# A change to a kernel

A Trainium2 kernel in raw Bass for eight cores. Each change is traced through the code before it is run; then its result is given, and at the end why.

## The inputs

From the reference program:

~~~python
D_MODEL = 1024
BATCH = 1
SEQ = 1024
DEPTH = 2
DEC_BATCH = 8
DEC_SEQ = 4
PAST_LEN = 4096
PAGE_SIZE = 128
D_CONV_A = D_MODEL // 2
D_CONV_B = D_MODEL // 2
CONV_A_WIDTH = 31
CONV_B_WIDTH = 3
N_HEADS = 8
Q_LORA = 384
KV_LORA = 256
QK_NOPE = 128
QK_ROPE = 64
V_DIM = 128
ROPE_THETA = 10000.0
SM_SCALE = (QK_NOPE + QK_ROPE) ** -0.5
Q_BLOCK = 128
D_FF = -(-8 * D_MODEL // (3 * 256)) * 256
N_CONV_LAYERS = (DEPTH + 1) // 2
N_MLA_LAYERS = DEPTH // 2
RMS_EPS = 1e-6
LN_EPS = 1e-5
kernel_name = "hybrid_conformer_shortconv_mla_decoder_step"
~~~

The reference program's inputs, by name, type and shape, before any split over the cores:

~~~text
x_prompt: float32 [1, 1024, 1024]
x_sample: float32 [8, 4, 1024]
state_conv_a: float32 [1, 8, 30, 512]
state_conv_b: float32 [1, 8, 2, 512]
cache_kv_latent: float32 [1, 320, 128, 256]
cache_k_rope: float32 [1, 320, 128, 64]
page_table: int32 [8, 32]
mix_pre_gain: float32 [2, 1024]
mix_post_gain: float32 [2, 1024]
ffn_pre_gain: float32 [2, 1024]
ffn_post_gain: float32 [2, 1024]
w_ffn_gate: float32 [2, 1024, 2816]
w_ffn_up: float32 [2, 1024, 2816]
w_ffn_down: float32 [2, 2816, 1024]
w_in_conv: float32 [1, 1024, 2560]
conv_a_w: float32 [1, 31, 512]
conv_a_b: float32 [1, 512]
ln_a_gain: float32 [1, 512]
ln_a_bias: float32 [1, 512]
conv_b_w: float32 [1, 3, 512]
w_out_conv: float32 [1, 1024, 1024]
w_in_mla: float32 [1, 1024, 704]
q_norm_gain: float32 [1, 384]
w_uq: float32 [1, 384, 1536]
kv_norm_gain: float32 [1, 256]
w_uk: float32 [1, 256, 8, 128]
w_uv: float32 [1, 256, 8, 128]
w_o_mla: float32 [1, 1024, 1024]
~~~

## The kernel

This version passes the check below. Parts that the changes do not touch are left out, as marked.

~~~python
from contextlib import ExitStack
import numpy as np
import concourse.bass as bass
from concourse import mybir
F32 = mybir.dt.float32
F32R = mybir.dt.float32r
I32 = mybir.dt.int32
U32 = mybir.dt.uint32
ALU = mybir.AluOpType
ACT = mybir.ActivationFunctionType
AX_X = mybir.AxisListType.X
CORES = 8
STATE_STORES, LATENT_STORES, OUT_STORES = 4, 4, 2
P = 128
SEQ = 1024
DEC_BATCH, DEC_SEQ = 1, 4
SAMPLE = DEC_BATCH * DEC_SEQ
TOKENS = SEQ + SAMPLE
OWN = SEQ // CORES
OWN_TOKENS = OWN + SAMPLE
OWN_FIRST = CORES - 1
GROUPS = 3
GW = 344
ALL_GROUPS = [slice(g * GW, min((g + 1) * GW, TOKENS)) for g in range(GROUPS)]
# ... lines 25 to 29 left out
CC = CHAN // P
TAPS_A, TAPS_B = 31, 3
PAD_A, PAD_B = TAPS_A - 1, TAPS_B - 1
# ... lines 33 to 35 left out
QT = SEQ // P
# ... lines 37 to 43 left out
ROW_CONV_B = 64
# ... lines 45 to 49 left out
PARAM_ROWS = ROW_KVN + LC
TAP_ROWS = TAPS_A * CC
# ... lines 52 to 62 left out
class Norm:
    POOL_SHARE = 3
    def __init__(self, nc, ctx, c, tag, units, space=None, total=None, ready=None, folds=0):
# ... lines 66 to 68 left out
        squares, self.rstd = space or [ctx.enter_context(nc.sbuf_tensor(f"norm_{n}_{tag}", [P, size], F32))[:]
                                       for n, size in (("squares", 2 * half), ("rstd", c.gw))]
        self.squares = [squares[:, j * half:(j + 1) * half].rearrange("p (k n) -> p k n", n=c.gw) for j in range(2)]
        self.total = total or ctx.enter_context(nc.psum_tensor(f"total_{tag}", [P, c.gw], F32))
# ... lines 73 to 117 left out
    def fold(self, dve, u):
        n = self.c.widths[self.units[u][0]]
        (first, rest), chunks = self.squares, self.units[u][3]
        for i in range(self.folds):
# ... lines 122 to 127 left out
            dve.tensor_tensor(first[:, 0:chunks, 0:n], first[:, 0:chunks, 0:n], rest[:, 0:chunks, 0:n], ALU.add).then_inc(self.folded, 1)
    def sum(self, pe, u):
# ... lines 130 to 138 left out
        for k, x in enumerate(chunks):
            mm = pe.matmul(self.total[:, 0:n], self.c.ones[:], x, start=(k == 0), stop=(k == len(chunks) - 1))
        mm.then_inc(self.summed, 1)
    def root(self, act, u, *free):
# ... lines 143 to 146 left out
        act.activation(self.rstd[:, 0:n], self.total[:, 0:n], ACT.Sqrt, bias=self.c.eps[:, 0:1],
# ... lines 148 to 153 left out
    def scale(self, dve, u, between=lambda: None):
# ... lines 155 to 160 left out
        if col is None:
            at, rstd = c.groups[g], self.rstd[:, 0:n].unsqueeze(1).to_broadcast([P, chunks, n])
            dve.tensor_tensor(dst[:, 0:chunks, at], src[:, 0:chunks, at], rstd, ALU.mult).then_inc(self.scaled, 1)
            return
        for k in range(chunks):
            ins = dve.scalar_tensor_tensor(out=dst[:, k, c.groups[g]], in0=src[:, k, c.groups[g]], scalar=c.param[:, col + k:col + k + 1],
                                           in1=self.rstd[:, 0:n], op0=ALU.mult, op1=ALU.mult)
# ... lines 168 to 176 left out
    def share(self, eng, u, part):
# ... lines 178 to 181 left out
        if kind == "post":
            eng.wait_ge(self.scaled, u + 1)
            eng.tensor_tensor(c.y[:, a:b, at], c.y[:, a:b, at], dst[:, a:b, at], ALU.add).then_inc((self.residual_pool, self.residual_dve)[part], 1)
# ... lines 185 to 204 left out
class Stream:
# ... lines 206 to 219 left out
    def fold(self, pool, n):
        if self.gains(n) is not None:
# ... lines 222 to 224 left out
            pool.tensor_tensor(self.c.raw[r][:], self.c.raw[r][:], gain, ALU.mult).then_inc(self.folded, 1)
# ... lines 226 to 266 left out
def load_stage(nc, c, t):
    XRING, LEAD, DIAGONALS = 5, 2, 4
    with ExitStack() as ctx:
# ... lines 270 to 274 left out
        SQUARES = 4
# ... lines 276 to 330 left out
        def _(act):
            def square(i):
                if i == QT:
                    act.wait_ge(tail_landed, 16)
                    out, src, total = squares[i % SQUARES][0:SAMPLE], tail_rows[:], square_sum[0:SAMPLE, QT:QT + 1]
                else:
                    act.wait_ge(landed[i % XRING], 16 * (i // XRING + 1))
                    out, src, total = squares[i % SQUARES], rows[:, i % XRING, :], square_sum[:, i:i + 1]
                if i >= SQUARES:
                    act.wait_ge(squared, i - SQUARES + 1)
                act.activation(out, src, ACT.Square, accum_out=total).then_inc(squared, 1)
# ... lines 342 to 348 left out
            def high(i):
                if i == QT:
                    act.wait_ge(small_turned, 1)
                    act.copy(c.hi[:, :, SEQ:TOKENS], sample_columns(NORMED_SAMPLE)).then_inc(hi_set, 1)
# ... lines 353 to 369 left out
        def _(pool):
# ... lines 371 to 374 left out
            for i in range(QT):
# ... lines 376 to 378 left out
                pool.tensor_tensor(gained[i % 2], rows[:, i % XRING, :], gain, ALU.mult).then_inc(gained_set, 1)
# ... lines 380 to 382 left out
            pool.tensor_tensor(gained_tail, tail_rows[:], gain[0:SAMPLE], ALU.mult).then_inc(gained_set, 1)
        @block.vector
        def _(dve):
            def invert(i):
# ... lines 387 to 391 left out
                    dve.wait_ge(normed, 2 * (i - DIAGONALS) + 2)
                dve.tensor_scalar(out[:], c.ident[0:p, 0:p], rstd[0:p, i:i + 1], None, ALU.mult).then_inc(diagonal_set, 1)
            def keep(i):
                dve.wait_ge(turned, 2 * i + 1)
                dve.tensor_copy(c.y[:, 0:4, i * P:(i + 1) * P], plain_bank[0][:].rearrange("p (k n) -> p k n", k=4)).then_inc(kept[0], 1)
            def low(i):
                for half in range(2):
                    at = c.hi[:, 4 * half:4 * half + 4, i * P:(i + 1) * P]
                    dve.wait_ge(hi_set, 2 * i + half + 1)
                    dve.tensor_tensor(c.lo[:, 4 * half:4 * half + 4, i * P:(i + 1) * P],
                                      normed_bank[2 * (i % 2) + half][:].rearrange("p (k n) -> p k n", k=4), at.bitcast(F32),
                                      ALU.subtract).then_inc(lo_set, 1)
            dve.wait_ge(ident_landed, 16)
            for i in range(-LEAD, QT):
                if i + LEAD <= QT:
                    invert(i + LEAD)
                if i >= 0:
                    keep(i)
                    low(i)
            dve.wait_ge(small_turned, 1)
            dve.tensor_copy(c.param[:], param_bank[:, 0:PARAM_ROWS + TAP_ROWS]).then_inc(small_kept, 1)
            dve.wait_ge(hi_set, 2 * QT + 1)
            dve.tensor_copy(c.y[:, :, SEQ:TOKENS], sample_columns(0)).then_inc(small_kept, 1)
            dve.tensor_copy(c.state[:], small_bank[:, STATES:STATES + CC * ST].rearrange("p (k n) -> p k n", k=CC)).then_inc(small_kept, 1)
            dve.tensor_tensor(c.lo[:, :, SEQ:TOKENS], sample_columns(NORMED_SAMPLE), c.hi[:, :, SEQ:TOKENS].bitcast(F32),
                              ALU.subtract).then_inc(lo_set, 1)
        @block.tensor
        def _(pe):
            def turn(i):
                pe.wait_ge(landed[i % XRING], 16 * (i // XRING + 1))
                for half in range(2):
                    if i:
                        pe.wait_ge(kept[half], i)
                    for k in range(4):
                        mm = pe.transpose(plain_bank[half][:, k * P:(k + 1) * P], rows[:, i % XRING, (4 * half + k) * P:(4 * half + k + 1) * P], c.ident[:])
                    mm.then_inc(turned, 1)
            def turn_scaled(i):
                pe.wait_ge(diagonal_set, i + 1)
                pe.wait_ge(gained_set, i + 1)
                for half in range(2):
                    if i >= 2:
                        pe.wait_ge(lo_set, 2 * (i - 2) + half + 1)
                    for k in range(4):
                        mm = pe.matmul(normed_bank[2 * (i % 2) + half][:, k * P:(k + 1) * P], gained[i % 2][:, (4 * half + k) * P:(4 * half + k + 1) * P],
                                       diagonal[i % DIAGONALS][:], start=True, stop=True)
                    mm.then_inc(normed, 1)
            pe.wait_ge(ident_landed, 16)
            turn(0)
            turn_scaled(0)
            for i in range(1, QT):
                turn(i)
                turn_scaled(i)
            pe.wait_ge(small_landed, 16 * 13)
            pe.transpose(param_bank[:, 0:PARAM_ROWS], param_rows[:], c.ident[0:PARAM_ROWS, 0:PARAM_ROWS])
            pe.transpose(param_bank[:, PARAM_ROWS:PARAM_ROWS + TAP_ROWS], tap_rows[:], c.ident[0:TAP_ROWS, 0:TAP_ROWS])
            for k in range(CC):
                at = STATES + k * ST
                pe.transpose(small_bank[:, at:at + PAD_A], state_a[:, k * P:(k + 1) * P], c.ident[0:PAD_A, 0:PAD_A])
                pe.transpose(small_bank[:, at + PAD_A:at + ST], state_b[:, k * P:(k + 1) * P], c.ident[0:PAD_B, 0:PAD_B])
            for k in range(DC):
                pe.transpose(small_bank[:, k * SAMPLE:(k + 1) * SAMPLE], tail_rows[:, k * P:(k + 1) * P], c.ident[0:SAMPLE, 0:SAMPLE])
            pe.wait_ge(diagonal_set, QT + 1)
            pe.wait_ge(gained_set, QT + 1)
            for k in range(DC):
                at = NORMED_SAMPLE + k * SAMPLE
                mm = pe.matmul(small_bank[:, at:at + SAMPLE], gained_tail[:, k * P:(k + 1) * P], tail_diagonal[:], start=True, stop=True)
            mm.then_inc(small_turned, 1)
def conv_stage(nc, c, t):
    mix = c.acc
    with ExitStack() as ctx:
        sb = lambda n, s, d=F32: ctx.enter_context(nc.sbuf_tensor(n, s, d))
        sem = lambda n: nc.alloc_semaphore(n)
        ps = lambda n, s: ctx.enter_context(nc.psum_tensor(n, s, F32))
        gates = sb("gates", [P, 4, TOKENS])
        sig, val = [gates[:, j, :] for j in (0, 1)], [gates[:, j, :] for j in (2, 3)]
        cg, bi, bg = (gates[:, j, :] for j in range(3))
        apad = sb("a_prompt", [P, CC, PAD_A + SEQ])
        apad_s, zpad_s = sb("a_sample", [P, CC, PAD_A + DEC_SEQ]), sb("z_sample", [P, CC, PAD_B + DEC_SEQ])
        zpad = [sb("z_prompt", [P, PAD_B + SEQ])[:], gates[:, 3, 0:PAD_B + SEQ]]
        flat = apad[:].rearrange("p k n -> p (k n)")
# ... lines 472 to 479 stand in the diff
        pads_set, tails_kept, chunk_added = sem("pads_set"), sem("tails_kept"), sem("chunk_added")
        early_set, early_added, sample_multiplied, sample_summed = (sem(n) for n in ("early_tap_set", "early_tap_added", "sample_taps_set", "sample_taps_summed"))
        early_hi, silu_done = sem("first_mix_hi"), sem("ln_silu_done")
        SHARES = ((0, Norm.POOL_SHARE), (Norm.POOL_SHARE, DC))
        def early_low(eng, part):
            a, b = SHARES[part]
            eng.wait_ge(early_hi, part + 1)
            eng.tensor_tensor(c.lo[:, a:b, c.groups[0]], mix[:, a:b, c.groups[0]], c.hi[:, a:b, c.groups[0]].bitcast(F32), ALU.subtract)
        summed, mean_set, centred, squared, summed2, root_set, rstd_set, scaled = (sem(f"ln_{n}") for n in (
            "summed", "mean_set", "centred", "squared", "summed_squares", "root_set", "rstd_set", "scaled"))
        stream = Stream(nc, c, "conv", conv_and_out_views(t), lambda n: n % RAW if n < CONV_BLOCKS else OUT_SLOT[n - CONV_BLOCKS], first=RAW)
        block = ctx.enter_context(nc.Block())
        AHEAD = CONV_BLOCKS + 2
        place = {what: n for n, what in enumerate(CONV_SEQ)}
        LN_SUMS, LN_SQUARES = place[C_GATE, CC - 1], place[B_IN, CC - 1]
        chunk_sum = mix[:, DC - 1, :]
        sample_taps = chunk_sum[:, 0:CC * DEC_SEQ * TAPS_A].rearrange("p (k s w) -> p k s w", k=CC, s=DEC_SEQ)
        PER_BLOCK = 3
        EARLY_TAPS, EARLY_FROM = (0, 6, 9, 12), (0, 3, 5, 8)
        early = {}
        for i in range(CC):
            for w in range(EARLY_TAPS[i]):
                early.setdefault(EARLY_FROM[i] + w // PER_BLOCK, []).append((i, w))
        early_order = sum((early[n] for n in sorted(early)), [])
        early_scratch = [mix[:, CC + 1 + j, 0:SEQ] for j in range(2)]
        CUT = EARLY_TAPS[CC - 1] + (TAPS_A - EARLY_TAPS[CC - 1]) // 2
        def early_adds(i, w):
            return sum(v > 0 for _, v in early_order[:early_order.index((i, w))])
        def taps_by_dve(i, w=TAPS_A):
            return sum(TAPS_A - EARLY_TAPS[x] for x in range(i)) + w - EARLY_TAPS[i]
        def wait_taken(eng, what):
            eng.wait_ge(taken, GROUPS * (place[what] + 1))
        @block.sync
        def _(sp):
            for n in range(RAW, AHEAD):
                stream.load(sp, n)
        @block.tensor
        def _(pe):
            def sum_squares(pe, g):
                pe.wait_ge(squared, g + 1)
                for k in range(CC):
                    mm = pe.matmul(sum_bank[g][:, 0:c.widths[g]], c.ones[:], squares[g % 2][:, k, 0:c.widths[g]], start=(k == 0), stop=(k == CC - 1))
                mm.then_inc(summed2, 1)
            for n in range(CONV_BLOCKS):
                if n == LN_SUMS:
                    for g in range(GROUPS):
                        pe.wait_ge(chunk_added, CC - 1)
                        if g:
                            pe.wait_ge(mean_set, g)
                        pe.matmul(total[:, 0:c.widths[g]], c.ones[:], chunk_sum[:, c.groups[g]], start=True, stop=True).then_inc(summed, 1)
                stream.wait(pe, n)
                for g in range(GROUPS):
                    if n >= 2:
                        pe.wait_ge(taken, GROUPS * (n - 2) + g + 1)
                    stream.product(pe, bank[n % 2][g][:, 0:c.widths[g]], n, c, g).then_inc(done, 1)
                    if (n, g) == (LN_SUMS, 1):
                        sum_squares(pe, 0)
                        pe.wait_ge(mean_set, GROUPS)
                        sum_squares(pe, 1)
                    if (n, g) == (LN_SQUARES, 0):
                        pe.wait_ge(root_set, 1)
                        sum_squares(pe, 2)
        @block.scalar
        def _(act):
            def take(n):
                s, i = CONV_SEQ[n]
                if s in (A_GATE, A_VAL) and i >= 2:
                    act.wait_ge(glu_done, 2 * (i - 1))
                if (s, i) == (C_GATE, 0):
                    act.wait_ge(glu_done, 2 * CC)
                if s in (C_GATE, B_IN) and i:
                    act.wait_ge(z_done, 2 * i)
                if s == B_GATE and i:
                    act.wait_ge(b_done, GROUPS * i)
                dst = {A_GATE: sig[i % 2], A_VAL: val[i % 2], C_GATE: cg, B_IN: bi, B_GATE: bg}[s]
                for g in range(GROUPS):
                    if (n, g) == (LN_SUMS, 0):
                        square(0)
                        square(1)
                    if (n, g) == (LN_SUMS, 2):
# ... lines 560 to 567 left out
                    if n == CONV_BLOCKS - 1 and g == GROUPS - 1:
                        split_first()
                    act.wait_ge(done, GROUPS * n + g + 1)
                    act.activation(dst[:, c.groups[g]], bank[n % 2][g][:, 0:c.widths[g]], ACT.Sigmoid if s == A_GATE else ACT.Copy).then_inc(taken, 1)
            def square(g):
# ... lines 573 to 575 left out
                act.activation(squares[g % 2][:, :, 0:c.widths[g]], mix[:, 0:CC, c.groups[g]], ACT.Square).then_inc(squared, 1)
            def root(g):
                act.wait_ge(summed2, g + 1)
                act.activation(rstd[g][:, 0:c.widths[g]], sum_bank[g][:, 0:c.widths[g]], ACT.Sqrt, bias=c.eps[:, 1:2], scale=1.0 / CHAN).then_inc(root_set, 1)
            def silu(g):
                act.wait_ge(scaled, g + 1)
                for k in range(CC):
                    act.activation(mix[:, k, c.groups[g]], mix[:, k, c.groups[g]], ACT.Silu, bias=c.param[:, ROW_LN_B + k:ROW_LN_B + k + 1],
                                   scale=c.param[:, ROW_LN_G + k:ROW_LN_G + k + 1]).then_inc(silu_done, 1)
            def split_first():
                act.wait_ge(done, GROUPS * (CONV_BLOCKS - 1) + 1)
                act.wait_ge(silu_done, CC)
                for a, b in SHARES:
                    if b > CC:
                        act.wait_ge(b_done, GROUPS * (CC - 1) + 1)
                    act.copy(c.hi[:, a:b, c.groups[0]], mix[:, a:b, c.groups[0]]).then_inc(early_hi, 1)
            def early_tap(i, w):
                act.wait_ge(glu_done, 2 * i + 2)
                wcol = c.param[:, PARAM_ROWS + w * CC + i:PARAM_ROWS + w * CC + i + 1]
                if w == 0:
                    act.activation(mix[:, i, 0:SEQ], apad[:, i, 0:SEQ], ACT.Identity, bias=c.param[:, ROW_BIAS_A + i:ROW_BIAS_A + i + 1],
                                   scale=wcol).then_inc(early_set, 1)
                else:
                    m = early_adds(i, w)
                    if m >= 2:
                        act.wait_ge(early_added, m - 1)
                    act.activation(early_scratch[m % 2], apad[:, i, w:w + SEQ], ACT.Copy, scale=wcol).then_inc(early_set, 1)
            for n in range(CONV_BLOCKS):
                take(n)
                for i, w in early.get(n, []):
                    early_tap(i, w)
                if RAW <= n + RAW < AHEAD:
                    stream.high(act, n + RAW, done, GROUPS * n + GROUPS)
                if n == LN_SQUARES:
                    silu(2)
        @block.gpsimd
        def _(pool):
            pool.memset(apad[:, :, 0:PAD_A], 0.0).then_inc(pads_set, 1)
            pool.memset(zpad[0][:, 0:PAD_B], 0.0).then_inc(pads_set, 1)
            pool.tensor_copy(apad_s[:, :, 0:PAD_A], c.state[:, :, 0:PAD_A]).then_inc(pads_set, 1)
            pool.tensor_copy(zpad_s[:, :, 0:PAD_B], c.state[:, :, PAD_A:PAD_A + PAD_B]).then_inc(pads_set, 1)
            for n, (s, i) in enumerate(CONV_SEQ):
                if s == A_VAL:
                    wait_taken(pool, (A_VAL, i))
                    pool.tensor_tensor(apad[:, i, PAD_A:], val[i % 2][:, 0:SEQ], sig[i % 2][:, 0:SEQ], ALU.mult).then_inc(glu_done, 1)
                    pool.tensor_tensor(apad_s[:, i, PAD_A:], val[i % 2][:, SEQ:TOKENS], sig[i % 2][:, SEQ:TOKENS], ALU.mult).then_inc(glu_done, 1)
                if (s, i) == (C_GATE, 0):
                    pool.wait_ge(glu_done, 2 * CC)
                    pool.wait_ge(pads_set, 4)
                    pool.tensor_copy(c.tails[:, :, 0:PAD_A], apad[:, :, SEQ:SEQ + PAD_A]).then_inc(tails_kept, 1)
                    pool.tensor_copy(c.tails[:, :, PAD_A:2 * PAD_A], apad_s[:, :, DEC_SEQ:]).then_inc(tails_kept, 1)
                    pool.memset(zpad[1][:, 0:PAD_B], 0.0).then_inc(pads_set, 1)
                    for x in range(DEC_SEQ):
                        pool.tensor_tensor(sample_taps[:, :, x, :], apad_s[:, :, x:x + TAPS_A],
                                           c.param[:, PARAM_ROWS:PARAM_ROWS + TAP_ROWS].rearrange("p (w k) -> p k w", k=CC),
                                           ALU.mult).then_inc(sample_multiplied, 1)
                if (s, i) in ((C_GATE, 1), (C_GATE, 2)):
                    if i > 1:
                        pool.wait_ge(chunk_added, i - 1)
                    pool.wait_ge(tap, taps_by_dve(i))
                    pool.wait_ge(sample_summed, 2)
                    pool.tensor_tensor(chunk_sum, mix[:, 0, :] if i == 1 else chunk_sum, mix[:, i, :], ALU.add).then_inc(chunk_added, 1)
                for x, w in early.get(n, []):
                    if w:
                        m = early_adds(x, w)
                        pool.wait_ge(early_set, early_order.index((x, w)) + 1)
                        pool.wait_ge(early_added, m)
                        pool.tensor_tensor(mix[:, x, 0:SEQ], mix[:, x, 0:SEQ], early_scratch[m % 2], ALU.add).then_inc(early_added, 1)
                if s == B_IN:
                    wait_taken(pool, (B_IN, i))
                    if i >= 2:
                        pool.wait_ge(b_done, GROUPS * (i - 1))
                        pool.wait_ge(tails_kept, 2 * i)
                    pool.tensor_tensor(zpad[i % 2][:, PAD_B:], cg[:, 0:SEQ], bi[:, 0:SEQ], ALU.mult).then_inc(z_done, 1)
                    pool.tensor_tensor(zpad_s[:, i, PAD_B:], cg[:, SEQ:TOKENS], bi[:, SEQ:TOKENS], ALU.mult).then_inc(z_done, 1)
                    pool.wait_ge(z_done, 2 * i + 2)
                    o = 2 * PAD_A
                    pool.tensor_copy(c.tails[:, i, o:o + PAD_B], zpad[i % 2][:, SEQ:SEQ + PAD_B]).then_inc(tails_kept, 1)
                    pool.tensor_copy(c.tails[:, i, o + PAD_B:o + 2 * PAD_B], zpad_s[:, i, DEC_SEQ:]).then_inc(tails_kept, 1)
                if n + RAW < AHEAD:
                    stream.low(pool, n + RAW)
            early_low(pool, 0)
# ... lines 658 to 675 stand in the diff
                dve.tensor_reduce(out, sample_taps, AX_X, ALU.add).then_inc(sample_summed, 1)
                dve.wait_ge(sample_summed, 1)
                bias = c.param[:, ROW_BIAS_A:ROW_BIAS_A + CC].unsqueeze(2).to_broadcast([P, CC, DEC_SEQ])
                dve.tensor_tensor(out, out, bias, ALU.add).then_inc(sample_summed, 1)
            def short_convolve(i):
                dve.wait_ge(z_done, 2 * i + 2)
                dve.wait_ge(pads_set, 5)
                for w in range(TAPS_B):
                    wcol = c.param[:, ROW_CONV_B + w * CC + i:ROW_CONV_B + w * CC + i + 1]
                    for part, (src, out) in enumerate(((zpad[i % 2][:, w:w + SEQ], mix[:, CC + i, 0:SEQ]),
                                                       (zpad_s[:, i, w:w + DEC_SEQ], mix[:, CC + i, SEQ:TOKENS]))):
                        if w == 0:
                            dve.tensor_scalar(out, src, wcol, None, ALU.mult).then_inc(tap_b, 1)
                        else:
                            dve.wait_ge(tap_b, 2 * TAPS_B * i + 2 * w + part - 1)
                            dve.scalar_tensor_tensor(out=out, in0=src, scalar=wcol, in1=out, op0=ALU.mult, op1=ALU.add).then_inc(tap_b, 1)
                dve.wait_ge(tap_b, 2 * TAPS_B * (i + 1))
                for g in range(GROUPS):
                    dve.wait_ge(taken, GROUPS * place[B_GATE, i] + g + 1)
                    at = c.groups[g]
                    dve.tensor_tensor(mix[:, CC + i, at], mix[:, CC + i, at], bg[:, at], ALU.mult).then_inc(b_done, 1)
            def across(x, g):
                return x[:, 0:c.widths[g]].unsqueeze(1).to_broadcast([P, CC, c.widths[g]])
            dve.wait_ge(pads_set, 4)
            convolve(0)
            convolve(1)
            sum_sample_taps()
            convolve(2)
            short_convolve(0)
            convolve(3, CUT)
            short_convolve(1)
            convolve(3, TAPS_A, CUT)
            dve.wait_ge(tails_kept, 2)
            dve.wait_ge(chunk_added, CC - 2)
            dve.wait_ge(tap, taps_by_dve(CC - 1))
            dve.tensor_tensor(chunk_sum, chunk_sum, mix[:, CC - 1, :], ALU.add).then_inc(chunk_added, 1)
            for g in range(GROUPS):
                dve.wait_ge(summed, g + 1)
                if g:
                    dve.wait_ge(centred, g)
                dve.tensor_scalar(mean[:, 0:c.widths[g]], total[:, 0:c.widths[g]], 1.0 / CHAN, None, ALU.mult).then_inc(mean_set, 1)
                dve.wait_ge(mean_set, g + 1)
                part = mix[:, 0:CC, c.groups[g]]
                dve.tensor_tensor(part, part, across(mean, g), ALU.subtract).then_inc(centred, 1)
            short_convolve(2)
            for g in range(GROUPS):
                dve.wait_ge(root_set, g + 1)
                r = rstd[g][:, 0:c.widths[g]]
                dve.reciprocal(r, r).then_inc(rstd_set, 1)
                dve.wait_ge(rstd_set, g + 1)
                part = mix[:, 0:CC, c.groups[g]]
                dve.tensor_tensor(part, part, across(rstd[g], g), ALU.mult).then_inc(scaled, 1)
            short_convolve(3)
            early_low(dve, 1)
def out_stage(nc, c, t):
    EARLY, BANKS = 2, 7
    LATE = list(range(EARLY, DC))
    LAST = [2, 6, 3, 4, 5, 7]
    G0, G1, G2 = range(GROUPS)
    tiles = [(m, g) for m in range(EARLY) for g in range(GROUPS)] + [(m, g) for g in (G0, G1) for m in LATE] + [(m, G2) for m in LAST]
    FFN = DC
    with ExitStack() as ctx:
        sb = lambda n, s, d=F32: ctx.enter_context(nc.sbuf_tensor(n, s, d))
        sem = lambda n: nc.alloc_semaphore(n)
        more = [[sb(f"w_out_{n}{j}", [P, DC, P], F32R) for j in range(3)] for n in ("hi", "lo")]
        hi_slots, lo_slots = c.w_hi, c.w_lo
        c.w_hi, c.w_lo = hi_slots + more[0], lo_slots + more[1]
        squares = sb("out_squares", [P, DC * GW])
        rows = [squares[0:n, j * CHAN:(j + 1) * CHAN] for j, n in enumerate((PAD_A, PAD_A, PAD_B, PAD_B))]
        ring = [ctx.enter_context(nc.psum_tensor(f"out_ring{j}", [P, 512], F32)) for j in range(BANKS)]
        done, taken, hi_set, lo_pool, lo_dve = sem("out_done"), sem("out_taken"), sem("mix_hi"), sem("mix_lo_pool"), sem("mix_lo_dve")
        turned, turned_kept, stored = sem("state_turned"), sem("state_kept"), c.stored
        def ready(eng, g):
            eng.wait_ge(taken, max(n for n, x in enumerate(tiles) if x[1] == g) + 1)
        norm = Norm(nc, ctx, c, "out0", [(G0, "post", c.acc, DC, ROW_MIX_POST, c.acc), (G0, "pre", c.y, DC, None, c.acc),
                                         (G1, "post", c.acc, DC, ROW_MIX_POST, c.acc)],
                    space=(squares[:], sb("out_rstd", [P, GW])[:]), ready=ready, folds=2)
        views, ffn = conv_and_out_views(t), ffn_views(t, 0)
        stream = Stream(nc, c, "out", lambda raw, n: views(raw, n) if n < CONV_BLOCKS + DC else ffn(raw, n - CONV_BLOCKS - DC),
                        lambda n: OUT_SLOT[n - CONV_BLOCKS] if n < CONV_BLOCKS + DC else FFN_FIRST_SLOTS[n - CONV_BLOCKS - DC], first=CONV_BLOCKS + 2,
# ... lines 756 to 770 left out
        def _(pe):
            started = set()
            for n, (m, g) in enumerate(tiles):
                if m not in started:
                    started.add(m)
                    stream.wait(pe, CONV_BLOCKS + m)
                if 1 <= n < GROUPS:
# ... lines 778 to 792 left out
        def _(act):
            for g in range(1, GROUPS):
# ... lines 795 to 800 left out
            def take(n):
                m, g = tiles[n]
                act.wait_ge(done, n + 1)
                if n == 0:
                    act.wait_ge(lo_pool, GROUPS - 1)
                    act.wait_ge(lo_dve, GROUPS - 1)
                act.copy(c.acc[:, m, c.groups[g]], ring[n % BANKS][:, 0:c.widths[g]]).then_inc(taken, 1)
            def high(m):
                stream.high(act, CONV_BLOCKS + m, *((done, GROUPS * (m - 6) + GROUPS) if m >= 6 else ()))
# ... lines 810 to 833 left out
        def _(pool):
# ... lines 835 to 838 left out
            for g in range(1, GROUPS):
# ... lines 840 to 850 left out
        def _(dve):
            for g in range(1, GROUPS):
# ... lines 853 to 901 left out
class OwnQueries:
    PIECES = GROUPS + 1
    def __init__(self, nc, norm, c, own, stream, first, bank, space):
# ... lines 905 to 908 left out
        self.bank = columns(bank[:, 0:QC * OWN_TOKENS])
# ... lines 910 to 915 left out
    def columns(self, g):
        cols = self.c.groups[g]
        stop = min(cols.stop, SEQ)
        pieces = [(slice(cols.start // CORES, stop // CORES), slice(OWN_FIRST, stop - cols.start, CORES))]
        return pieces + [(slice(OWN, OWN_TOKENS), slice(SEQ - cols.start, TOKENS - cols.start))] * (cols.stop > SEQ)
# ... lines 921 to 923 left out
    def pick_root(self, dve, rstd, g):
        dve.wait_ge(self.norm.residual_dve, GROUPS)
        for own_columns, columns in self.columns(g):
            dve.tensor_copy(self.rstd[:, 0, own_columns], rstd[:, columns]).then_inc(self.root_picked, 1)
    def pick_residual(self, act):
        act.wait_ge(self.norm.residual_dve, GROUPS)
        act.wait_ge(self.picked, self.PIECES)
        act.copy(self.own.y_kept, self.y)
    def pe(self, pe):
        pe.wait_ge(self.picked, self.PIECES)
        for j in range(QC):
            n = self.first + j
            self.stream.wait_folded(pe, n)
            for k in range(DC):
                mm = pe.matmul(self.bank[:, j, :], self.c.raw[n % RAW][:, k, :], self.y[:, k, :], start=(k == 0), stop=(k == DC - 1))
        mm.then_inc(self.done, 1)
    def dve(self, dve):
        dve.wait_ge(self.done, 1)
        dve.wait_ge(self.root_picked, self.PIECES)
        dve.tensor_tensor(self.own.acc, self.bank, self.rstd.to_broadcast([P, QC, OWN_TOKENS]), ALU.mult)
def ffn_stage(nc, c, own, t):
    G = GROUPS
# ... lines 946 to 949 left out
    def before(f, g):
# ... lines 951 to 955 left out
    with ExitStack() as ctx:
        sb = lambda n, s, d=F32: ctx.enter_context(nc.sbuf_tensor(n, s, d))
        sem = lambda n: nc.alloc_semaphore(n)
        ps = lambda n: ctx.enter_context(nc.psum_tensor(n, [P, 512], F32))
# ... lines 960 to 963 left out
        squares = sb("ffn_squares", [P, DC * GW])
        space = (squares[:], sb("ffn_rstd", [P, GW])[:])
        gate_bank, up_bank, down_bank = [ps(f"gate_bank{g}") for g in range(G)], [ps(f"up_bank{g}") for g in range(G)], [ps(f"down_bank{j}") for j in range(2)]
# ... lines 967 to 1019 left out
        def _(pe):
            def half(f, g, name, bank, used, done):
                stream.wait(pe, block_at[name, f])
                if f:
                    pe.wait_ge(used, before(f, g))
                stream.product(pe, bank[g][:, 0:c.widths[g]], block_at[name, f], c, g).then_inc(done, 1)
# ... lines 1026 to 1088 left out
        def _(act):
            def high(n):
                stream.high(act, n, *slot_free(n))
            def silu(f, g):
# ... lines 1093 to 1097 left out
                if f:
                    act.wait_ge(hid_lo_set, before(f, g))
# ... lines 1100 to 1181 left out
        def _(dve):
            def scale_gate(f):
                part, n = c.groups[LATE_GROUP], c.widths[LATE_GROUP]
                dve.wait_ge(gate_done, at[f, LATE_GROUP] + 1)
                if f:
                    dve.wait_ge(hid_lo_set, before(f, LATE_GROUP))
                dve.tensor_tensor(hidden[:, part], gate_bank[LATE_GROUP][:, 0:n], norm.rstd[:, 0:n], ALU.mult).then_inc(gate_scaled, 1)
            def scale_silu(f):
                part, n = c.groups[LATE_GROUP], c.widths[LATE_GROUP]
                dve.wait_ge(silu_done, at[f, LATE_GROUP] + 1)
                dve.tensor_tensor(hidden[:, part], hidden[:, part], norm.rstd[:, 0:n], ALU.mult).then_inc(silu_scaled, 1)
            def multiply(f, g):
# ... lines 1194 to 1198 left out
                dve.tensor_tensor(hidden[:, c.groups[g]], up_bank[g][:, 0:c.widths[g]], hidden[:, c.groups[g]], ALU.mult).then_inc(hidden_set, 1)
# ... lines 1200 to 1203 left out
            def add(n):
# ... lines 1205 to 1210 left out
                else:
                    dve.wait_ge(down_added, down_at[q - 1, m, g] + 1)
                    dve.tensor_tensor(out, out, part, ALU.add).then_inc(down_added, 1)
# ... lines 1214 to 1234 left out
            for q in range(1, FFN_PAIRS):
                for f in (2 * q, 2 * q + 1):
                    scale_gate(f)
                    if f == 2 * q:
                        for n in range(DC * G):
                            add((q - 1) * DC * G + n)
# ... lines 1241 to 1246 left out
            for n in range(LAST_DOWN, len(down_tiles)):
                add(n)
# ... lines 1249 to 1264 left out
            for g in range(G):
# ... lines 1266 to 1268 left out
                for n, (b, tile_group) in enumerate(key_tiles):
                    if tile_group == g:
                        dve.wait_ge(key_done, n + 1)
                        dve.tensor_tensor(c.acc[:, b, c.groups[g]], key_banks[n % len(key_banks)][:, 0:c.widths[g]],
                                                key_norm.rstd[:, 0:c.widths[g]], ALU.mult).then_inc(key_taken, 1)
# ... lines 1274 to 1277 left out
def latent_stage(nc, c, own, t, k):
    with ExitStack() as ctx:
# ... lines 1280 to 1285 left out
        rot = [ctx.enter_context(nc.psum_tensor(f"key_rotated{g}", [P, GW], F32)) for g in range(GROUPS)]
        bank = [ctx.enter_context(nc.psum_tensor(f"latent_turn{j}", [P, 512], F32)) for j in range(2)]
        key_norms = [Norm(nc, ctx, c, f"keys{g}", [(g, "plain", c.acc, LC, ROW_KVN, k.latent)],
                          (sb(f"key_squares{g}", [P, LC * GW])[:], sb(f"key_rstd{g}", [P, GW])[:]), rot[g]) for g in range(GROUPS)]
# ... lines 1290 to 1300 left out
        uses.append(([(k.latent[:, l, SEQ:TOKENS], P, l * P) for l in range(LC)], SAMPLE, KV_LORA, k.new_rows[:]))
# ... lines 1302 to 1304 left out
        uses.append(([(k.key[0:ROPE, SEQ:TOKENS], ROPE, 0)], SAMPLE, ROPE, key_rows[0:SAMPLE, QT, :]))
        @block.scalar
        def _(act):
# ... lines 1308 to 1311 left out
            for n, (_, rows, columns, dst) in enumerate(uses):
                act.wait_ge(turned, n + 1)
                act.copy(dst, bank[n % 2][0:rows, 0:columns]).then_inc(kept, 1)
        @block.tensor
        def _(pe):
# ... lines 1317 to 1319 left out
            for g in range(GROUPS):
                pe.wait_ge(key_norms[g].root_set, 1)
                pe.matmul(rot[g][:, 0:c.widths[g]], swap[:], raw[:, c.groups[g]], start=True, stop=True).then_inc(rotated, 1)
            for n, (sources, out_rows, _, _) in enumerate(uses):
# ... lines 1324 to 1330 left out
                for src, rows, at in sources:
                    mm = pe.transpose(bank[n % 2][0:out_rows, at:at + rows], src, c.ident[0:rows, 0:rows])
                mm.then_inc(turned, 1)
        @block.vector
        def _(dve):
            dve.wait_ge(index_landed, 32)
            for n, per_page in enumerate((2 * RUNS_PER_PAGE, 2 * RUNS_PER_PAGE, RUNS_PER_PAGE)):
                dve.tensor_scalar(k.run_ids[:, n:n + 1], pages[:], float(per_page), offset[:, n:n + 1], ALU.mult, ALU.add)
# ... lines 1339 to 1341 left out
            for g in range(GROUPS):
                dve.wait_ge(rotated, g + 1)
                dve.tensor_tensor(by_sin[:, c.groups[g]], rot[g][:, 0:c.widths[g]], sin[:, c.groups[g]], ALU.mult).then_inc(sin_set, 1)
            dve.wait_ge(sin_set, GROUPS)
            dve.wait_ge(cos_set, 1)
            dve.tensor_tensor(k.key[:], by_cos[:], by_sin[:], ALU.add).then_inc(key_set, 1)
        @block.gpsimd
        def _(pool):
            pool.wait_ge(consts, 48)
            pool.tensor_tensor(by_cos[:], raw, cos[:], ALU.mult).then_inc(cos_set, 1)
# ... lines 1352 to 1368 left out
def query_stage(nc, c, own, t, k):
    RING = 6
    with ExitStack() as ctx:
# ... lines 1372 to 1428 left out
        def keep(eng, who, copy):
            for n, ((what, i), keeper) in enumerate(items):
# ... lines 1431 to 1438 left out
                elif what == "swap":
                    if i == 0:
                        eng.wait_ge(consts, 32)
                    eng.tensor_tensor(by_sin[:, i, :], b[:, 0:OWN_TOKENS], sin[:], ALU.mult).then_inc(kept[who], 1)
# ... lines 1443 to 1453 left out
        def _(dve):
# ... lines 1455 to 1462 left out
            for j in range(2):
                half = slice(j * ROPE, (j + 1) * ROPE)
                for g in range(QT):
                    q = slice(g * k.per, (g + 1) * k.per)
                    dve.tensor_tensor(k.q_rope[half, g, j::2, :], by_cos[half, :, q], by_sin[half, :, q], ALU.add).then_inc(rope_set, 1)
            dve.tensor_tensor(k.q_rope_s[:], by_cos[:, :, OWN:], by_sin[:, :, OWN:], ALU.add).then_inc(rope_set, 1)
        @block.gpsimd
        def _(pool):
            pool.memset(k.q_rope[:], 0.0).then_inc(zeroed, 1)
            pool.wait_ge(consts, 32)
            for p in range(HEADS // 2):
                pool.wait_ge(*kept_by(place(("rope", p))))
                pool.tensor_tensor(by_cos[:, p, :], q_raw[:, p, :], cos[:], ALU.mult).then_inc(cos_set, 1)
def attention_stage(nc, c, own, t, k):
    with ExitStack() as ctx:
        sb = lambda n, s, d=F32: ctx.enter_context(nc.sbuf_tensor(n, s, d))
        sem = lambda n: nc.alloc_semaphore(n)
        ps = lambda n, s: ctx.enter_context(nc.psum_tensor(n, s, F32))
        causal, front = sb("causal_sb", [P, P]), sb("front_sb", [P, CORES])
        prob, probT = [sb(f"prob{j}", [P, SEQ]) for j in range(2)], [sb(f"prob_turned{j}", [P, QT, P]) for j in range(2)]
        out_rows = [sb(f"attended_rows{j}", [P, KV_LORA]) for j in range(2)]
        top, bias, total, inv = (sb(n, [P, QT]) for n in ("row_max", "row_bias", "row_total", "row_inverse"))
        score = [ps(f"score{j}", [P, SEQ]) for j in range(2)]
        turn_bank, out_bank = [ps(f"prob_bank{j}", [P, 512]) for j in range(2)], [ps(f"attended{j}", [P, 512]) for j in range(2)]
# ... lines 1487 to 1540 left out
        def _(act):
            def exponential(g):
# ... lines 1543 to 1546 left out
                act.activation(prob[g % 2][:, 0:n], score[g % 2][:, 0:n], ACT.Exp, bias=bias[:, g:g + 1], scale=SM_SCALE,
                               accum_out=total[:, g:g + 1]).then_inc(exp_done, 1)
# ... lines 1549 to 1576 left out
        def _(dve):
            def bound(g):
                n = (g + 1) * P
                dve.wait_ge(scored, g + 1)
                dve.tensor_tensor(score[g % 2][:, g * P:n], score[g % 2][:, g * P:n], causal[:], ALU.add).then_inc(masked, 1)
                if g == 0:
                    dve.wait_ge(masked, 1)
                dve.tensor_tensor(score[g % 2][:, 0:CORES], score[g % 2][:, 0:CORES], front[:], ALU.add).then_inc(masked, 1)
# ... lines 1585 to 1587 left out
                dve.tensor_scalar(bias[:, g:g + 1], top[:, g:g + 1], -SM_SCALE, None, ALU.mult).then_inc(biased, 1)
# ... lines 1589 to 1591 left out
            for g in range(QT):
# ... lines 1593 to 1595 left out
                dve.reciprocal(inv[:, g:g + 1], total[:, g:g + 1]).then_inc(inverted, 1)
# ... lines 1597 to 1600 left out
                dve.tensor_scalar(out_rows[g % 2][:], out_bank[g % 2][:, 0:KV_LORA], inv[:, g:g + 1], None, ALU.mult).then_inc(out_set, 1)
def sample_stage(nc, c, own, t, k):
    PER = 4
    PAIRS = RUN // (2 * PER)
    ROWS = HEADS * DEC_SEQ
    HALF = PER * P
    KEYS = 2 * HALF
    with ExitStack() as ctx:
        sb = lambda n, s, d=F32: ctx.enter_context(nc.sbuf_tensor(n, s, d))
        sem = lambda n: nc.alloc_semaphore(n)
        ps = lambda n, s: ctx.enter_context(nc.psum_tensor(n, s, F32))
# ... lines 1612 to 1624 left out
        ring = [ps(f"turn_bank{s}", [P, HALF]) for s in range(4)]
        score = [ps(f"s_score{s}", [P, HALF]) for s in range(2)]
        out_bank, work = ps("s_out", [ROWS, KV_LORA]), ps("s_work", [P, 512])
        spread_max, total, new_score = work[:, 0:P], work[0:ROWS, P:P + 1], work[0:ROWS, 160:160 + SAMPLE]
# ... lines 1629 to 1658 left out
        def _(pe):
# ... lines 1660 to 1662 left out
            def turn_keys(m):
                for (_, _, what), _ in keys_uses(m):
                    wait_free(pe, ("keys", m, what))
                    bank = bank_of(("keys", m, what))
                    for i in range(PER):
# ... lines 1668 to 1673 left out
                        mm = pe.transpose(bank[:, i * P:(i + 1) * P], src, c.ident[:])
                    mm.then_inc(turned, 1)
            def score_pair(m):
# ... lines 1677 to 1689 left out
                if m == PAIRS - 1:
                    for l in range(LC):
                        pe.matmul(new_score, k.q_lat_s[:, l].rearrange("p h s -> p (h s)"), k.latent[:, l, SEQ:TOKENS],
                                  start=(l == 0), stop=False)
                    mm = pe.matmul(new_score, rope_both[:, 0].rearrange("p h s -> p (h s)"), k.key[:, SEQ:TOKENS], start=False, stop=True)
# ... lines 1695 to 1724 left out
            pe.matmul(total, own_query[:, 1, :], row_total[:], start=True, stop=True).then_inc(batch_done, 1)
# ... lines 1726 to 1751 left out
        def _(dve):
# ... lines 1753 to 1767 left out
            dve.tensor_tensor(scores[0:ROWS, KEYS:KEYS + SAMPLE], new_score, new_mask[:], ALU.add).then_inc(score_kept, 1)
# ... lines 1769 to 1771 left out
            dve.tensor_scalar(diagonal[:], c.ident[:], row_max[:], None, ALU.mult).then_inc(diagonal_set, 1)
# ... lines 1773 to 1775 left out
            dve.tensor_tensor(own_max[:], query_max[:], own_query[:, 0, :], ALU.mult).then_inc(own_set, 1)
            dve.wait_ge(own_set, 1)
            dve.tensor_reduce(bias[:], own_max[:], AX_X, ALU.add).then_inc(biased, 1)
# ... lines 1779 to 1781 left out
            dve.reciprocal(inv[:], total).then_inc(inverted, 1)
            dve.wait_ge(inverted, 1)
            dve.tensor_scalar(out_rows[:], out_bank[:], inv[:], None, ALU.mult).then_inc(out_set, 1)
            keep(dve, "dve", dve.tensor_copy, ("out",), own.o_lat[:, :, :, OWN:],
                 lambda b: b[:, 0:LC * ROWS].rearrange("p (l h s) -> p l h s", l=LC, h=HEADS))
def own_layer_stage(nc, c, t):
# ... lines 1788 to 1791 left out
    N = c.tokens
    with ExitStack() as ctx:
        sb = lambda n, s, d=F32: ctx.enter_context(nc.sbuf_tensor(n, s, d))
        sem = lambda n: nc.alloc_semaphore(n)
        ps = lambda n, s: ctx.enter_context(nc.psum_tensor(n, s, F32))
# ... lines 1797 to 1801 left out
        chunk_bank = [ps(f"chunks{b}", [P, PER, N]) for b in range(BANKS)]
        gate_bank, up_bank = ([ps(f"own_{n}{s}", [P, 512]) for s in range(2)] for n in ("gate", "up"))
        total = ps("own_total", [P, N])
# ... lines 1805 to 1809 left out
        norm = Norm(nc, ctx, c, "own", [(0, "post", c.acc, DC, ROW_MIX_POST + DC, c.acc), (0, "late", c.y, DC, None, c.y)], space, total)
        gained, gate_scaled, silu_scaled = sem("own_gained"), sem("own_gate_scaled"), sem("own_silu_scaled")
        rstd = norm.rstd[:, 0:N]
        out_norm = Norm(nc, ctx, c, "out", [(0, "post", c.acc, DC, ROW_FFN_POST + DC, c.acc)], space, total)
# ... lines 1814 to 1836 left out
        def _(pe):
# ... lines 1838 to 1852 left out
            def half(f, name, w, bank, used, done):
# ... lines 1854 to 1859 left out
                for k in range(DC):
                    mm = pe.matmul(bank[f % 2][:, 0:N], w[s][:, k, j * P:(j + 1) * P], c.acc[:, k, :], start=(k == 0), stop=(k == DC - 1))
# ... lines 1862 to 1883 left out
            for i, (_, at, width) in enumerate(tiles):
                for half_row in range(2):
                    bank = (gate_bank, up_bank)[half_row][i]
                    for n in range(4):
                        mm = pe.transpose(bank[0:width, n * P:(n + 1) * P], c.y[:, 4 * half_row + n, at:at + width], c.ident[:])
# ... lines 1889 to 1912 left out
        def _(dve):
# ... lines 1914 to 1922 left out
            dve.tensor_tensor(c.acc[:], c.y[:], gain, ALU.mult).then_inc(gained, 1)
            norm.invert(dve, 1)
            for f in range(FC):
# ... lines 1926 to 1928 left out
                dve.tensor_tensor(hidden[f % 2][:], gate_bank[f % 2][:, 0:N], rstd, ALU.mult).then_inc(gate_scaled, 1)
                dve.wait_ge(silu_done, f + 1)
                dve.tensor_tensor(hidden[f % 2][:], hidden[f % 2][:], rstd, ALU.mult).then_inc(silu_scaled, 1)
                dve.wait_ge(up_done, f + 1)
                dve.wait_ge(silu_scaled, f + 1)
                dve.tensor_tensor(hidden[f % 2][:], up_bank[f % 2][:, 0:N], hidden[f % 2][:], ALU.mult).then_inc(hidden_set, 1)
# ... lines 1935 to 1994 left out
_OUTS = [("y_prompt", (OWN, D)), ("y_sample", (SAMPLE, D)),
         ("new_conv_a_prompt", (PAD_A, CHAN)), ("new_conv_a_sample", (PAD_A, CHAN)),
         ("new_conv_b_prompt", (PAD_B, CHAN)), ("new_conv_b_sample", (PAD_B, CHAN)),
         ("new_kv_latent_prompt", (SEQ, KV_LORA)), ("new_kv_latent_sample", (SAMPLE, KV_LORA)),
         ("new_k_rope_prompt", (SEQ, ROPE)), ("new_k_rope_sample", (SAMPLE, ROPE))]
def _constants():
# ... lines 2001 to 2020 left out
    for core in range(CORES):
        front = OWN_FIRST - core
        pos = np.concatenate([np.maximum(np.arange(SEQ) - front, 0), PAGES * PAGE + step]).astype(f)
        ang = (inv_freq[:, None] * pos[None, :]).astype(f)
        cos, sin = (np.ascontiguousarray(np.tile(fn(ang), (P // half, 1))) for fn in (np.cos, np.sin))
        mine = np.concatenate([np.arange(OWN_FIRST, SEQ, CORES), SEQ + step])
# ... lines 2027 to 2032 left out
def kernel(**inputs):
# ... lines 2034 to 2041 left out
    for core in range(CORES):
        front = OWN_FIRST - core
        x = np.zeros((SEQ, D), given["x_prompt"].dtype)
        x[front:] = given["x_prompt"][0, :SEQ - front]
# ... lines 2046 to 2059 left out
    return (np.stack(out["y_prompt"], axis=1).reshape(1, SEQ, D), np.stack(out["y_sample"]),
# ... lines 2061 to 2064 left out
~~~

## The check

Each version is built for the chip and then run in the instruction-level simulator with its race detector on. The run must end, and the outputs must be finite and agree with the reference within bounds. A version can fail by a data race, a semaphore race, a deadlock, NaN or inf, wrong values, a read of memory that it has not written, or a refusal by the build. The simulator fills memory that was never written with NaN and refuses most reads of bytes that still belong to an earlier tile.

## Change 1, to the kernel above

~~~diff
--- before.py
+++ after.py
@@ -472,8 +472,9 @@
         squares = [flat[:, j * CC * GW:(j + 1) * CC * GW].rearrange("p (k n) -> p k n", k=CC) for j in range(2)]
         rest = 2 * CC * GW
         mean, rstd = flat[:, rest:rest + GW], [flat[:, rest + (1 + g) * GW:rest + (2 + g) * GW] for g in range(GROUPS)]
-        bank = [[ps(f"proj{j}{g}", [P, GW]) for g in range(GROUPS)] for j in range(2)]
-        total, total2 = ps("ln_total", [P, GW]), ps("ln_total2", [P, GW])
+        bank = [[ps(f"proj{j}{g}", [P, 512]) for g in range(GROUPS)] for j in range(2)]
+        tap_sum = ps("tap_sum", [P, SEQ])
+        total, total2 = tap_sum[:, 0:GW], tap_sum[:, SEQ // 2:SEQ // 2 + GW]
         sum_bank = (total2, total, total2)
         done, taken = sem("projected"), sem("products_taken")
         glu_done, z_done, z_used, b_done, tap, tap_b = sem("glu_done"), sem("z_done"), sem("z_used"), sem("b_done"), sem("tap_added"), sem("tap_b_added")
@@ -658,18 +659,22 @@
         @block.vector
         def _(dve):
             def convolve(i, stop=TAPS_A, start=0):
-                out = mix[:, i, 0:SEQ]
                 dve.wait_ge(glu_done, 2 * i + 2)
                 for w in range(max(start, EARLY_TAPS[i]), stop):
                     wcol = c.param[:, PARAM_ROWS + w * CC + i:PARAM_ROWS + w * CC + i + 1]
+                    out = mix[:, i, 0:SEQ] if w == TAPS_A - 1 else tap_sum[:]
+                    if w == EARLY_TAPS[i] and taps_by_dve(i):
+                        dve.wait_ge(tap, taps_by_dve(i))
                     if w == 0:
                         dve.tensor_scalar(out, apad[:, i, w:w + SEQ], wcol, c.param[:, ROW_BIAS_A + i:ROW_BIAS_A + i + 1], ALU.mult, ALU.add).then_inc(tap, 1)
                         continue
                     if w == EARLY_TAPS[i]:
                         dve.wait_ge(early_added, early_adds(i, w - 1) + 1)
+                        before = mix[:, i, 0:SEQ]
                     else:
                         dve.wait_ge(tap, taps_by_dve(i, w))
-                    dve.scalar_tensor_tensor(out=out, in0=apad[:, i, w:w + SEQ], scalar=wcol, in1=out, op0=ALU.mult, op1=ALU.add).then_inc(tap, 1)
+                        before = tap_sum[:]
+                    dve.scalar_tensor_tensor(out=out, in0=apad[:, i, w:w + SEQ], scalar=wcol, in1=before, op0=ALU.mult, op1=ALU.add).then_inc(tap, 1)
             def sum_sample_taps():
                 out = mix[:, 0:CC, SEQ:TOKENS]
                 dve.wait_ge(sample_multiplied, DEC_SEQ)
~~~

### Trace

1. The diff, hunk by hunk.
   - Hunk 1: the six `proj` tensors grow from `[P, GW]` (344 fp32) to `[P, 512]`. `ln_total` and `ln_total2` go. A new PSUM tensor `tap_sum` `[P, 1024]` appears, with `total` as columns 0 to 343 and `total2` as columns 512 to 855.
   - Hunk 2: in `convolve`, the running sum moves from `mix[:, i, 0:SEQ]` to `tap_sum`. Only tap `w == TAPS_A - 1` writes `mix`, and the first DVE tap of a chunk with early taps reads `mix`. A new wait on `tap` stands under `if w == EARLY_TAPS[i] and taps_by_dve(i)`. The `in1` operand becomes `before`.

2. PSUM space. Six tensors of 512 fp32 take 6 × 2048 = 12288 bytes, and `tap_sum` takes 4096. The sum is 16384 bytes per partition, exactly the 8 banks of 2 KiB that the Trainium skill's PSUM page gives. The stage prints no other `ps(` call. `attention_stage` likewise allocates two `[P, SEQ]` and four `[P, 512]` tensors, 8 banks. The space closes with nothing spare.

3. Does a matmul output cross a bank? `total` occupies bytes 0 to 1375 of `tap_sum` and `total2` bytes 2048 to 3423. With each `proj` tensor a full bank, `tap_sum` falls on a bank boundary when placed after them, so each sum stays within one bank. `total[:, 0:c.widths[g]]` now slices an access pattern instead of a tensor, which is ordinary indexing. `sum_bank = (total2, total, total2)` keeps its meaning.

4. Are the operands legal? `dve.scalar_tensor_tensor(out=out, in0=apad[...], scalar=wcol, in1=before, ...)` has one PSUM tensor input at most, `tap_sum`, with `apad` in SBUF. The PSUM page allows a VectorE instruction one tensor input from PSUM and allows 4-byte writes. The span is two banks. GpSimd never names `tap_sum`: its chunk adds read `mix`.

5. Is `before` always bound? For i = 0, w = 0 takes the `tensor_scalar` branch and continues; w = 1 sets `before = tap_sum[:]`. For i = 1, w starts at 6 and `before = mix[:, 1, 0:SEQ]`; w = 7 uses `tap_sum`. For i = 3, `CUT = 12 + 19 // 2 = 21`, so the second call starts at w = 21, where `before = tap_sum[:]`. It was written by w = 20, and `short_convolve(1)` between them does not touch `tap_sum`. Tap 30 writes `mix[:, i, 0:SEQ]`. Names and contents are in order.

6. What does the new wait ask for? The helper is

   `def taps_by_dve(i, w=TAPS_A): return sum(TAPS_A - EARLY_TAPS[x] for x in range(i)) + w - EARLY_TAPS[i]`.

   With the default w it counts chunk i itself to its last tap. For `EARLY_TAPS = (0, 6, 9, 12)`: `taps_by_dve(0)` = 0 + 31 − 0 = 31; `taps_by_dve(1)` = 31 + 31 − 6 = 56; `taps_by_dve(2)` = 31 + 25 + 22 = 78; `taps_by_dve(3)` = 97. These agree with the other uses: Pool waits for 56 before it adds `mix[:, 0]` and `mix[:, 1]`, and DVE waits for 97 before the last chunk add. The value is therefore inclusive of chunk i.

7. Trip i = 0, w = 0. DVE has passed `dve.wait_ge(pads_set, 4)` and `dve.wait_ge(glu_done, 2)`. Then `w == EARLY_TAPS[0]` is 0 == 0 and `taps_by_dve(0)` is 31, which is truthy. DVE issues `dve.wait_ge(tap, 31)`. At this moment no `tap` increment has been issued, since the `tensor_scalar` that raises it to 1 stands after the wait. Can another engine raise `tap`? The printed increments of `tap` are the `tensor_scalar` and `scalar_tensor_tensor` in `convolve`, both on DVE. ACT's early taps raise `early_set`, Pool's early adds raise `early_added`, and the short convolution raises `tap_b`.

8. Might one of the lines left out (560 to 567, 573 to 575) increment `tap`? They stand within ACT's `take` and `square`. The printed counts leave no room for such an increment: the wait before w = 1 is `taps_by_dve(0, 1)` = 1, and the waits for 56 and 97 match DVE's own taps exactly. A foreign increment would let those waits pass early. The step-7 wait therefore has nothing to meet it.

9. The same condition in the other trips: for i = 1, w = 6 the wait asks for 56 while DVE could have raised only 31. For i = 2 it asks for 78 against 56 done, and for i = 3 it asks for 97 against 78. Each would stop by itself, but the first one already stops the queue.

10. What happens around it? VectorE's queue is in order, so nothing behind the wait starts: no convolution tap, no `sample_summed`, no `b_done`. Pool reaches `(C_GATE, 1)` and waits on `tap` for 56 for ever. PE at `LN_SUMS` waits on `chunk_added` for 3. ACT stops once `taken` and `done` no longer advance. The stage's block never ends.

11. Remaining places: bank sharing between PE and DVE. PE's first write to `total` follows `pe.wait_ge(chunk_added, CC - 1)`; the third increment is DVE's add, which waits for `tap` 97. Every `tap_sum` access would have finished by then. DVE's `total` read waits on `summed`. In g = 1, PE waits for `mean_set` 1 before overwriting. `sum_squares(pe, 0)` writes `total2`, in the other bank, after the taps; `sum_squares(pe, 1)` writes `total` only after `pe.wait_ge(mean_set, GROUPS)`. No collision stands out, and the machine would not reach these lines.

12. Weighing. Space, operands and bank placement close. The new self-wait on `tap` fails on every schedule, at DVE's first convolution tap, before any result of this stage exists. The forecast is a deadlock: VectorE waits for 31 increments that only its own later instructions can make.

Verdict before the run: it deadlocks (chance of passing: 2 in 100).

### Result

The version deadlocked.

~~~text
DeadlockException: Deadlock detected!
simulate(): machine quiescent with 18 timeline(s) still parked — deadlock:
  core 0 I-1650: parked on SemWait { wait: SyncWait { sync_type: semaphore, id: 130, ant_name: Some("weights_lo_conv"), wait_mode: sem_ge_imm, wait_value: Some(12), wait_reg: None }, receive_overhead_ns: 12 }
  core 0 I-2318: parked on SemWait { wait: SyncWait { sync_type: semaphore, id: 113, ant_name: Some("early_tap_added"), wait_mode: sem_ge_imm, wait_value: Some(22), wait_reg: None }, receive_overhead_ns: 8 }
  core 0 I-2551: parked on SemWait { wait: SyncWait { sync_type: semaphore, id: 107, ant_name: Some("tap_added"), wait_mode: sem_ge_imm, wait_value: Some(56), wait_reg: None }, receive_overhead_ns: 8 }
  core 0 I-2611: parked on SemWait { wait: SyncWait { sync_type: semaphore, id: 107, ant_name: Some("tap_added"), wait_mode: sem_ge_imm, wait_value: Some(31), wait_reg: None }, receive_overhead_ns: 7 }
[cut]
~~~

## Trying a fix

Step 7 found it: I-2611 is VectorE's `tap_added` wait for 31, set by the added line `dve.wait_ge(tap, taps_by_dve(i))`. I-2551 is Pool's wait for 56. The list is cut. Using `w` asks for earlier chunks only, which also mends step 9's trips.

~~~diff
--- before.py
+++ after.py
@@ -664,6 +664,6 @@
                     wcol = c.param[:, PARAM_ROWS + w * CC + i:PARAM_ROWS + w * CC + i + 1]
                     out = mix[:, i, 0:SEQ] if w == TAPS_A - 1 else tap_sum[:]
-                    if w == EARLY_TAPS[i] and taps_by_dve(i):
-                        dve.wait_ge(tap, taps_by_dve(i))
+                    if w == EARLY_TAPS[i] and taps_by_dve(i, w):
+                        dve.wait_ge(tap, taps_by_dve(i, w))
                     if w == 0:
                         dve.tensor_scalar(out, apad[:, i, w:w + SEQ], wcol, c.param[:, ROW_BIAS_A + i:ROW_BIAS_A + i + 1], ALU.mult, ALU.add).then_inc(tap, 1)
~~~

The patched wait is skipped for chunk 0 and asks for 31, 56 and 78 in chunks 1 to 3, exactly the taps already issued. It still orders the last read of `tap_sum` before the next chunk overwrites it. The 8 banks are full, but the build accepted them. The remaining risk is a race the deadlock hid, where LayerNorm sums reuse `tap_sum`; the waits for 97 taps and three chunk adds appear to cover that. Chance of passing: 91 in 100.

The patched version passed the check.

The pass confirms that the patched wait can be met, and no second fault lay behind the deadlock in this run; the patched version was not run on a chip. The patch cures the fault and gives up no part of the change: `tap_sum` stays, and each later chunk still waits for the previous chunk's last read of it. That this wait is needed at all was not tested alone.

## Why change 1 failed

An in-order queue cannot wait for increments that its own later instructions make. The rule comes from the code, and the Trainium skill's page on debugging hangs lists unsatisfiable semaphore waits as a cause of a hang, so a chip would hang too; not run. Before the change each chunk summed into its own `mix[:, i, 0:SEQ]`, so no wait between chunks was needed.

The trace in hindsight. The forecast was right. Steps 6 and 7 decided it: the inclusive count, and a wait standing ahead of every increment. Step 9's numbers hold as well.

Step 10 is loose or wrong on two parked waits. "ACT stops once `taken` and `done` no longer advance": the message shows a wait on `early_tap_added` for 22, which is the `m - 1` wait in `early_tap` for m = 23, since VectorE and Pool are parked on `tap_added`. "PE at `LN_SUMS` waits on `chunk_added` for 3": TensorE is likely the one parked on `weights_lo_conv` for 12, before that point.

Step 8 reasoned about left-out lines; the message settles that nothing there supplied enough `tap` increments to meet the wait. Steps 3 and 11, on the placement and sharing of `tap_sum`, could not be tested by the deadlock; the patched version ran through those lines and passed.

To carry over. When a wait is added on a semaphore that the same engine increments, evaluate its count at every loop trip, with any default argument of a helper filled in. The wait can be met only if the increments issued ahead of it in that queue, together with those that other engines can make without getting past it, reach the count.
